# A change to a kernel

A Trainium2 kernel in Tile. Each change is traced through the code before it is run; then its result is given, and at the end why.

## The inputs

From the reference program:

~~~python
D_MODEL = 1024
BATCH = 1
SEQ = 1024
DEPTH = 2
N_MIXERS = 2
N_A_LAYERS = (DEPTH + N_MIXERS - 1) // N_MIXERS
N_B_LAYERS = DEPTH // N_MIXERS
D_FF = 4 * D_MODEL
RMS_EPS = 1e-6
ROPE_THETA = 10000.0
N_MOD = 6
D_RNN = 1280
LRU_BLOCKS = 5
LRU_BLOCK = D_RNN // LRU_BLOCKS
CONV_WIDTH = 4
LRU_C = 8.0
N_HEADS = 16
HEAD_DIM = D_MODEL // N_HEADS
KV_DIM = HEAD_DIM
IDX_HEADS = 8
IDX_DIM = 64
TOPK_MAX = 256
Q_BLOCK = 128
B_WIDTHS = (N_HEADS * HEAD_DIM, KV_DIM, KV_DIM, IDX_HEADS * IDX_DIM, IDX_DIM, IDX_HEADS)
B_IN = sum(B_WIDTHS)
B_SPLITS = tuple(int(v) for v in np.cumsum(B_WIDTHS)[:-1])
kernel_name = "hybrid_rglru_dsa_adaln_trunk"
_drawn_inputs = setup_inputs
def setup_inputs(seed: int = 0) -> dict:
    key = jax.random.key(seed)
    ks = iter(jax.random.split(key, 32))
    f32 = jnp.float32
    def nrm(shape, scale):
        return jax.random.normal(next(ks), shape, f32) * scale
    x = nrm((BATCH, SEQ, D_MODEL), 1.0)
    c = nrm((BATCH, D_MODEL), 1.0)
    norm_mix_g = 1.0 + nrm((DEPTH, D_MODEL), 0.02)
    norm_ffn_g = 1.0 + nrm((DEPTH, D_MODEL), 0.02)
    ada_w = nrm((DEPTH, D_MODEL, N_MOD * D_MODEL), D_MODEL ** -0.5)
    ada_b = nrm((DEPTH, N_MOD * D_MODEL), 0.01)
    a_w_in = nrm((N_A_LAYERS, D_MODEL, 2 * D_RNN), D_MODEL ** -0.5)
    a_conv_w = nrm((N_A_LAYERS, CONV_WIDTH, D_RNN), CONV_WIDTH ** -0.5)
    a_conv_b = nrm((N_A_LAYERS, D_RNN), 0.01)
    a_gate_r_w = nrm((N_A_LAYERS, LRU_BLOCKS, LRU_BLOCK, LRU_BLOCK), LRU_BLOCK ** -0.5)
    a_gate_r_b = nrm((N_A_LAYERS, D_RNN), 0.01)
    a_gate_i_w = nrm((N_A_LAYERS, LRU_BLOCKS, LRU_BLOCK, LRU_BLOCK), LRU_BLOCK ** -0.5)
    a_gate_i_b = nrm((N_A_LAYERS, D_RNN), 0.01)
    a_pow = jax.random.uniform(next(ks), (N_A_LAYERS, D_RNN), f32, 0.9, 0.999)
    s = a_pow ** (1.0 / LRU_C)
    a_lambda = jnp.log(s) - jnp.log1p(-s)
    a_w_out = nrm((N_A_LAYERS, D_RNN, D_MODEL), D_RNN ** -0.5)
    b_w_in = nrm((N_B_LAYERS, D_MODEL, B_IN), D_MODEL ** -0.5)
    b_q_norm_g = 1.0 + nrm((N_B_LAYERS, HEAD_DIM), 0.02)
    b_k_norm_g = 1.0 + nrm((N_B_LAYERS, KV_DIM), 0.02)
    b_w_out = nrm((N_B_LAYERS, N_HEADS * HEAD_DIM, D_MODEL), (N_HEADS * HEAD_DIM) ** -0.5)
    ffn_w1 = nrm((DEPTH, D_MODEL, D_FF), D_MODEL ** -0.5)
    ffn_w2 = nrm((DEPTH, D_FF, D_MODEL), D_FF ** -0.5)
    return {"x": x, "c": c, "norm_mix_g": norm_mix_g, "norm_ffn_g": norm_ffn_g,
            "ada_w": ada_w, "ada_b": ada_b, "a_w_in": a_w_in, "a_conv_w": a_conv_w,
            "a_conv_b": a_conv_b, "a_gate_r_w": a_gate_r_w, "a_gate_r_b": a_gate_r_b,
            "a_gate_i_w": a_gate_i_w, "a_gate_i_b": a_gate_i_b, "a_lambda": a_lambda,
            "a_w_out": a_w_out, "b_w_in": b_w_in, "b_q_norm_g": b_q_norm_g,
            "b_k_norm_g": b_k_norm_g, "b_w_out": b_w_out, "ffn_w1": ffn_w1, "ffn_w2": ffn_w2}
def setup_inputs(seed=0):
    import zlib
    import numpy as np
    out = dict(_drawn_inputs(seed))
    spreads = {}
    factors = {'norm_mix_g': 3.127,
     'norm_ffn_g': 3.694,
     'a_conv_b': 3.728,
     'a_gate_r_b': 8.0,
     'a_gate_i_b': 8.0,
     'b_q_norm_g': 24.32,
     'b_k_norm_g': 29.172}
    for name, (base, spread) in spreads.items():
        noise = np.random.default_rng([zlib.crc32(name.encode()), seed]).standard_normal(out[name].shape)
        drawn = base * np.exp(spread * noise) if base else spread * noise
        out[name] = __import__('jax').numpy.asarray(drawn.astype(out[name].dtype))
    for name, factor in factors.items():
        out[name] = (out[name] * factor).astype(out[name].dtype)
    return out
~~~

## The kernel

This version passes the check below. Parts that the changes do not touch are left out, as marked.

~~~python
from contextlib import ExitStack
import numpy as np
import concourse.bass as bass
import concourse.tile as tile
from concourse import mybir
from concourse.masks import make_identity
FT = mybir.dt.float32
FR = mybir.dt.float32r
BF = mybir.dt.bfloat16
I32 = mybir.dt.int32
AF = mybir.ActivationFunctionType
OP = mybir.AluOpType
AX = mybir.AxisListType
S = 1024
D = 1024
KT = 8
HT = 512
P = 128
FF = 4096
DR = 1280
NBLK = 5
EPS = 1e-6
NEG = -1e30
FLAG = -3e38
DEAD = -1e38
TOPK = 256
GELU_C = 0.7978845608028654
ROPE_INV = [
# ... lines 29 to 36 left out
INS = ["x", "c", "norm_mix_g", "norm_ffn_g", "ada_w", "ada_b", "a_w_in", "a_conv_w", "a_conv_b",
       "a_gate_r_w", "a_gate_r_b", "a_gate_i_w", "a_gate_i_b", "a_lambda", "a_w_out", "b_w_in",
       "b_q_norm_g", "b_k_norm_g", "b_w_out", "ffn_w1", "ffn_w2"]
class Norm:
    def __init__(self, T, h):
        self.T, self.h = T, h
    def sq(self, kt):
        T, nc = self.T, self.T.nc
        x = T.x[self.h, kt]
        if kt == 0:
            self.acc = T.nlong()
            nc.scalar.activation(self.acc, x, AF.Square)
        else:
            sq = T.nshort()
            nc.scalar.activation(sq, x, AF.Square)
            nc.vector.tensor_tensor(self.acc, self.acc, sq, op=OP.add)
    def sq_all(self):
        for kt in range(KT):
            self.sq(kt)
    def stat(self, sums=None):
        T, nc = self.T, self.T.nc
        if sums is None:
            sums = T.ps()[:, 0:4]
            for c in range(4):
                nc.tensor.matmul(sums[:, c:c + 1], self.acc[:, c * P:(c + 1) * P], T.ones[:, 0:1],
                                 start=True, stop=True)
        r = T.small([P, 4], "rs")
        nc.vector.tensor_scalar(r, sums, 1.0 / D, EPS, op0=OP.mult, op1=OP.add)
        r2 = T.small([P, 4], "rs")
        nc.gpsimd.tensor_tensor(r2, r, T.mhalf[:, 0:4], op=OP.pow)
        self.dg = T.nlong()
        for c in range(4):
            nc.vector.tensor_scalar(self.dg[:, c * P:(c + 1) * P], T.ident, r2[:, c:c + 1], None, op0=OP.mult)
    def bc(self, keep=None):
        T, nc = self.T, self.T.nc
        ps = T.ps() if keep is None else T.pd()[:, 0]
        nc.tensor.matmul(ps, T.ones, self.dg, start=True, stop=True)
        if keep is not None:
            self.rstd = keep
            nc.scalar.copy(self.rstd, ps)
        else:
            self.rstd = ps
    def apply1(self, kt, A, sh, first=False):
        T, nc = self.T, self.T.nc
        t = T.nshort()
# ... lines 82 to 86 left out
            nc.scalar.activation(t, t, AF.Identity, bias=b, scale=a)
            nc.vector.tensor_tensor(hl, t, hh.bitcast(FT), op=OP.subtract)
        else:
            nc.vector.tensor_tensor(t, T.x[self.h, kt], self.rstd, op=OP.mult)
            nc.vector.tensor_scalar(t, t, a, b, op0=OP.mult, op1=OP.add)
            nc.scalar.copy(hh, t)
            nc.gpsimd.tensor_tensor(hl, t, hh.bitcast(FT), op=OP.subtract)
        return hh, hl
    def apply(self, A, sh):
        return [self.apply1(kt, A, sh) for kt in range(KT)]
class FFN:
    NP = FF // 256
    def __init__(self, T, l, g2, hx, tail):
        self.T, self.l, self.g2, self.hx, self.tail = T, l, g2, hx, tail
        self.W1, self.W2, self.H = {}, {}, {}
    def load1(self, p):
        T, w1 = self.T, self.T.i["ffn_w1"]
        self.W1[p] = [T.weights(w1[self.l, q * 512:(q + 1) * 512, p * 256:(p + 1) * 256]
                                .rearrange("(k p) c -> p k c", p=P), [4, 256]) for q in range(2)]
    def load2(self, p, c):
        T, w2 = self.T, self.T.i["ffn_w2"]
        self.W2[p, c] = T.weights(w2[self.l, 2 * p * P:(2 * p + 2) * P, c * 512:(c + 1) * 512]
                                  .rearrange("(j p) c -> p j c", p=P), [2, 512])
    def f1(self, p, h, square="dve", mid={}):
        T, nc = self.T, self.T.nc
        pd = T.pd()
        for kt in range(KT):
            if kt in mid:
                mid[kt]()
            wh, wl = self.W1[p][kt // 4]
            for j in range(2):
                s = slice(j * P, (j + 1) * P)
                T.mm3(pd[:, j], (wh[:, kt % 4, s], wl[:, kt % 4, s]), self.hx[h][kt], kt == 0, kt == KT - 1)
        for j in range(2):
            r = T.tmp("r")
            nc.scalar.activation(r, pd[:, j], AF.Relu)
            if square == "dve":
                nc.vector.tensor_tensor(r, r, r, op=OP.mult)
            else:
                nc.scalar.activation(r, r, AF.Square)
            qh, ql = T.hidR(), T.hidR()
            nc.scalar.copy(qh, r)
            nc.any.tensor_tensor(ql, r, qh.bitcast(FT), op=OP.subtract)
            self.H[p, h, j] = (qh, ql)
            T.pump()
    def f2(self, ps_, h, m0=0, m1=KT, load=False):
        T, nc = self.T, self.T.nc
        kk = [(p, j) for p in ps_ for j in range(2)]
        for m in range(m0, m1):
            if load and m % 4 == 0:
                for p in ps_:
                    self.load2(p, m // 4)
            ps = T.ps()
            s = slice(m % 4 * P, (m % 4 + 1) * P)
            for k, (p, j) in enumerate(kk):
                wh, wl = self.W2[p, m // 4]
                T.mm3(ps, (wh[:, j, s], wl[:, j, s]), self.H[p, h, j], k == 0, k == len(kk) - 1)
            xt = T.x[h, m]
            nc.vector.scalar_tensor_tensor(xt, ps, self.g2[:, m:m + 1], xt, op0=OP.mult, op1=OP.add)
            if ps_[-1] == self.NP - 1:
                self.tail(h, m)
            T.pump()
    def single(self, h, p0=0, mid={}, done=0):
        NP = self.NP
        for p in range(p0, min(p0 + 4, NP)):
            if p >= p0 + done:
                self.load1(p)
                self.f1(p, h, "act", mid)
        for p in range(p0, NP, 2):
            self.f2([p, p + 1], h, load=True)
            for q in (p + 4, p + 5):
                if q < NP:
                    self.load1(q)
                    self.f1(q, h, "act", mid)
class Trunk:
    def __init__(self, ctx, tc, ins, out):
        self.ctx, self.tc, self.nc = ctx, tc, tc.nc
        self.i, self.out = ins, out
        nc = self.nc
        self.const = ctx.enter_context(tc.tile_pool(name="const", bufs=1))
        self.wp = ctx.enter_context(tc.tile_pool(name="wp", bufs=5))
        self.smp = ctx.enter_context(tc.tile_pool(name="smp", bufs=6))
        self.np = ctx.enter_context(tc.tile_pool(name="np", bufs=3))
        self.act = ctx.enter_context(tc.tile_pool(name="act", bufs=54))
        self.psum = ctx.enter_context(tc.tile_pool(name="psum", bufs=8, space=bass.MemoryType.PSUM))
        self.dram = ctx.enter_context(tc.tile_pool(name="dram", bufs=1, space=bass.MemoryType.DRAM))
        self.tp = None
        self.n = 0
        self.x, self.xd = {}, {}
        self.fill = []
        self.fillpe = []
        self.bg, self.rate, self.due = None, 1, 0
        self.lo = [1]
        self.ada_late = []
        self.ident = self.const.tile([P, P], FT, name="ident")
        make_identity(nc, self.ident)
        self.identR = self.const.tile([P, P], FR, name="identR")
        nc.vector.tensor_copy(self.identR, self.ident)
        self.ones = self.const.tile([P, P], FT, name="ones")
        nc.vector.memset(self.ones, 1.0)
        self.mhalf = self.const.tile([P, 32], FT, name="mhalf")
        nc.vector.memset(self.mhalf, -0.5)
    def nm(self, s):
        self.n += 1
        return f"{s}{self.n}"
    def ps(self):
        return self.psum.tile([P, 512], FT, name=self.nm("ps"), tag="ps", bufs=4)
    def pd(self):
        return self.psum.tile([P, 2, 512], FT, name=self.nm("pd"), tag="pd", bufs=2)
    def tile(self):
        return self.act.tile([P, HT], FT, name=self.nm("a"), tag="a")
    def tileR(self):
        return self.act.tile([P, HT], FR, name=self.nm("a"), tag="a")
    def tmp(self, s="t"):
        return self.tp.tile([P, HT], FT, name=self.nm(s), tag="t")
    def tmpR(self, s="t"):
        return self.tp.tile([P, HT], FR, name=self.nm(s), tag="t")
    def nlong(self):
        return self.np.tile([P, HT], FT, name=self.nm("nl"), tag="nl", bufs=4)
    def nshort(self):
        return self.np.tile([P, HT], FT, name=self.nm("ns"), tag="ns")
    def hidR(self):
        return self.tmpR("hid") if self.layer == 0 or self.hidpool else self.tileR()
    def small(self, shape, tag):
        return self.smp.tile(shape, FT, name=self.nm(tag), tag=tag)
    def pepump(self, n=1):
        for _ in range(n):
            if self.fillpe:
                self.fillpe.pop(0)()
    def mix(self, w=1):
        self.due += w * self.rate
        while self.due >= 1 and self.bg is not None:
            self.due -= 1
            if next(self.bg, self) is self:
                self.bg = None
    def finish(self):
        for _ in self.bg or ():
            pass
        self.bg = None
    def pump(self, n=1):
        for _ in range(n):
            if self.fill:
                self.fill.pop(0)()
    def drain(self):
        while self.fill:
            self.fill.pop(0)()
    def weights(self, srcs, shape):
        nc = self.nc
        raw = self.wp.tile([P] + shape, FT, name=self.nm("raw"), tag="raw", bufs=3)
        if not isinstance(srcs, list):
            srcs = [(Ellipsis, srcs)]
        for idx, src in srcs:
            nc.sync.dma_start(raw if idx is Ellipsis else raw[idx], src)
        wh = self.wp.tile([P] + shape, FR, name=self.nm("wh"), tag="wh")
        wl = self.wp.tile([P] + shape, FR, name=self.nm("wl"), tag="wl")
        nc.scalar.copy(wh, raw)
        self.lo.append(self.lo.pop(0))
        eng = nc.gpsimd if self.lo[-1] else nc.vector
        eng.tensor_tensor(wl, raw, wh.bitcast(FT), op=OP.subtract)
        return wh, wl
    def mm3(self, out, w, x, start, stop):
        pe = self.nc.tensor
        (wh, wl), (xh, xl) = w, x
        pe.matmul(out, wh, xh, start=start, stop=False)
        pe.matmul(out, wh, xl, start=False, stop=False)
        pe.matmul(out, wl, xh, start=False, stop=stop)
    def params(self):
        nc, i = self.nc, self.i
        self.col = self.const.tile([P, 224], FT, name="col")
# ... lines 256 to 262 left out
        q.dma_start(t2[32:72, 0:P], i["a_conv_w"].rearrange("l w (k p) -> (l w k) p", p=P))
        for a, n in enumerate(["a_conv_b", "a_gate_r_b", "a_gate_i_b", "a_lambda"]):
            q.dma_start(t2[72 + 10 * a:82 + 10 * a, 0:P], i[n].rearrange("l (k p) -> (l k) p", p=P))
        ps = self.ps()
# ... lines 267 to 269 left out
        nc.vector.tensor_copy(col[:, 0:216], ps[:, 0:216])
        self.ada_b = lambda l, j: col[:, 8 + l * 48 + j * 8:8 + l * 48 + j * 8 + 8]
        self.gmix = lambda l: col[:, 104 + l * 8:112 + l * 8]
        self.gffn = lambda l: col[:, 120 + l * 8:128 + l * 8]
        self.convw = lambda w, k: col[:, 136 + w * 10 + k:137 + w * 10 + k]
        self.convb = lambda k: col[:, 176 + k:177 + k]
        th = self.small([P, 8], "th")
        nc.scalar.activation(th, col[:, 0:8], AF.Tanh, scale=0.5)
        self.cond = self.const.tile([P, 8], FT, name="cond")
        nc.vector.scalar_tensor_tensor(self.cond, th, 1.0, col[:, 0:8], op0=OP.add, op1=OP.mult)
        nc.vector.tensor_scalar(self.cond, self.cond, 0.5, None, op0=OP.mult)
    def lru_params(self):
        nc, col = self.nc, self.col
        hb = self.const.tile([P, 20], FT, name="hb")
        nc.vector.tensor_scalar(hb, col[:, 186:206], 0.5, None, op0=OP.mult)
        self.hbr = lambda k: hb[:, k:k + 1]
        self.hbi = lambda k: hb[:, 10 + k:11 + k]
        lam = col[:, 206:216]
        v = nc.vector
# ... lines 289 to 303 left out
        sp = self.const.tile([P, 20], FT, name="sp")
# ... lines 305 to 307 left out
        v.tensor_scalar(sp[:, 10:20], acc, -4.0, None, op0=OP.mult)
        self.sp = lambda k: sp[:, k:k + 1]
        self.nsp = lambda k: sp[:, 10 + k:11 + k]
    def ada_fill(self, chunks):
        todo = []
        for c in chunks:
            macs, fin = self.ada(*c)
            todo += macs[:3] + self.ada_late + macs[3:]
            self.ada_late = [fin]
        self.fill += todo + [lambda: None] * 3 + self.ada_late
        self.ada_late = []
    def ada(self, l, j, gain=None):
        nc = self.nc
        m = self.const.tile([P, KT], FT, name=f"mod{l}{j}")
        self.mod[l, j] = m
        st = {}
        def mac(k):
            if k == 0:
                st["acc"] = [self.tile(), self.tile()]
            s = self.cond[:, k:k + 1]
            for c in range(2):
                r = self.tile()
# ... lines 330 to 336 left out
        def fin():
            t = self.small([P, KT], "adat")
            for c in range(2):
                ps = self.ps()
# ... lines 341 to 346 left out
            else:
                t2 = self.small([P, KT], "adat")
                nc.vector.tensor_tensor(t2, t, self.ada_b(l, j), op=OP.add)
                nc.vector.scalar_tensor_tensor(m, t2, 1.0, gain, op0=OP.add, op1=OP.mult)
        return [lambda k=k: mac(k) for k in range(KT)], fin
    def load_x(self, h, pool):
        tk = {}
        for t in range(4):
            r = (h * 4 + t) * P
            tk[t] = pool.tile([P, D], FT, name=self.nm("st"), tag="st")
            self.nc.sync.dma_start(tk[t], self.i["x"][0, r:r + P])
        return lambda t, kt: tk[t] if kt is None else tk[t][:, kt * P:(kt + 1) * P]
    def turn_x(self, h, tk):
        nc = self.nc
        for kt in range(KT):
            ps = self.ps()
            for t in range(4):
                nc.tensor.transpose(ps[:, t * P:(t + 1) * P], tk(t, kt), self.ident)
            self.x[h, kt] = self.tile()
            nc.vector.tensor_copy(self.x[h, kt], ps)
    def startup(self, pool, norm, normb):
        nc, V, A = self.nc, self.nc.vector, self.nc.scalar
        A0 = self.mod[0, 1] = self.const.tile([P, KT], FT, name="mod01")
        S0 = self.mod[0, 0] = self.const.tile([P, KT], FT, name="mod00")
        def raw():
            return pool.tile([P, D], FT, name=self.nm("st"), tag="st")
# ... lines 373 to 378 left out
        self.turn_x(0, tk)
        norm.stat(ss)
        norm.bc(keep=self.nlong())
        pd = [self.pd(), self.pd()]
        acc = [pd[0][:, 0], pd[0][:, 1], pd[1][:, 0], pd[1][:, 1], self.ps(), self.ps()]
        wt, ad = {}, {}
        def load(kt):
            c0 = kt * P
            a = []
            for k in (0, 4):
                r = raw()
                rv = r.rearrange("p (k e c) -> p k e c", k=4, e=2)
                for e, j in enumerate((1, 0)):
                    nc.sync.dma_start(rv[:, :, e], self.i["ada_w"][0, k * P:(k + 4) * P, j * D + c0:j * D + c0 + P]
                                      .rearrange("(k p) c -> p k c", p=P))
                a.append(r)
            ad[kt] = a
            w = raw()
            for q, f in enumerate((0, DR, 256)):
                nc.sync.dma_start(w[:, q * 256:(q + 1) * 256], self.i["a_w_in"][0, c0:c0 + P, f:f + 256])
            wt[kt] = w
        sums = {}
        def mac(kt):
            s = pool.tile([P, 2 * P], FT, name=self.nm("ma"), tag="ma", bufs=2)
            for k in range(KT):
                c = self.cond[:, k:k + 1]
                v = ad[kt][k // 4][:, (k % 4) * 256:(k % 4 + 1) * 256]
                if k == 0:
                    V.tensor_scalar(s, v, c, None, op0=OP.mult)
                else:
                    V.scalar_tensor_tensor(s, v, c, s, op0=OP.mult, op1=OP.add)
            sums[kt] = s
        def cols(kt):
            ps = self.ps()
            for e in range(2):
                nc.tensor.transpose(ps[:, e * P:(e + 1) * P], sums[kt][:, e * P:(e + 1) * P], self.ident)
            t = self.small([P, 2], "mt")
            V.tensor_reduce(t, ps[:, 0:256].rearrange("p (e k) -> p e k", e=2), axis=AX.X, op=OP.add)
            k = slice(kt, kt + 1)
            V.tensor_tensor(S0[:, k], t[:, 1:2], self.ada_b(0, 0)[:, k], op=OP.add)
            t2 = self.small([P, 1], "mt2")
            V.tensor_tensor(t2, t[:, 0:1], self.ada_b(0, 1)[:, k], op=OP.add)
            V.scalar_tensor_tensor(A0[:, k], t2, 1.0, self.gmix(0)[:, k], op0=OP.add, op1=OP.mult)
        h = []
        for kt in range(KT):
            load(kt)
        mac(0)
        cols(0)
        for kt in range(KT):
            h.append(norm.apply1(kt, A0, S0, first=True))
            wh = self.wp.tile([P, 768], FR, name=self.nm("wh"), tag="wh")
            wl = self.wp.tile([P, 768], FR, name=self.nm("wl"), tag="wl")
            A.copy(wh, wt[kt][:, 0:768])
            nc.gpsimd.tensor_tensor(wl, wt[kt][:, 0:768], wh.bitcast(FT), op=OP.subtract)
            if kt + 1 < KT:
                mac(kt + 1)
            for f in range(6):
                if f == 3 and kt + 1 < KT:
                    cols(kt + 1)
                s = slice(f * P, (f + 1) * P)
                self.mm3(acc[f], (wh[:, s], wl[:, s]), h[kt], kt == 0, kt == KT - 1)
        tk = self.load_x(1, pool)
        ss = self.small([P, 4], "rs")
        for t in range(4):
            A.activation(raw(), tk(t, None), AF.Square, accum_out=ss[:, t:t + 1])
        self.turn_x(1, tk)
        normb.stat(ss)
        return h, (acc[0:2], acc[2:4], acc[4:6])
    def mixer0(self, hx, g1, tail, first, plan):
# ... lines 448 to 450 left out
        halo = self.const.tile([P, 10, 3], FT, name="halo")
        last = self.const.tile([P, 10], FT, name="hlast")
        def wcols(c0):
            return [self.weights(w_in[0, q * 512:(q + 1) * 512, c0:c0 + 256].rearrange("(k p) c -> p k c", p=P),
                                 [4, 256]) for q in range(2)]
        def proj(W, h):
            pd = self.pd()
            pss = [pd[:, 0], pd[:, 1]]
            for kt in range(KT):
                wh, wl = W[kt // 4]
                for j in range(2):
                    s = slice(j * P, (j + 1) * P)
                    self.mm3(pss[j], (wh[:, kt % 4, s], wl[:, kt % 4, s]), hx[h][kt], kt == 0, kt == KT - 1)
            return pss
        def conv(u, h, pss=None):
# ... lines 466 to 485 left out
        def gate(u, h, pss=None):
            pss = pss or proj(wcols(DR + u * 256), h)
            for j in range(2):
                s = self.tmp("g2")
                A.activation(s, pss[j], AF.Square)
                V.tensor_scalar(s, s, 0.044715, 1.0, op0=OP.mult, op1=OP.add)
                V.tensor_tensor(s, s, pss[j], op=OP.mult)
                A.activation(s, s, AF.Tanh, scale=GELU_C)
                V.scalar_tensor_tensor(s, s, 1.0, pss[j], op0=OP.add, op1=OP.mult)
                gt[u, j] = s
# ... lines 496 to 534 left out
        def oproj(u, h):
            W = [self.weights(w_out[0, (2 * u + j) * P:(2 * u + j + 1) * P, :], [D]) for j in range(2)]
            for m in range(KT):
                ps = self.ps()
                s = slice(m * P, (m + 1) * P)
                for j in range(2):
                    wh, wl = W[j]
                    self.mm3(ps, (wh[:, s], wl[:, s]), Y[u, h, j], j == 0, j == 1)
                xt = self.x[h, m]
                V.scalar_tensor_tensor(xt, ps, g1()[:, m:m + 1], xt, op0=OP.mult, op1=OP.add)
                if u == NBLK - 1:
                    tail(h, m)
        conv(0, 0, first[0])
        gate(0, 0, first[1])
        conv(1, 0, first[2])
        for k, step in enumerate(plan):
            if callable(step):
                step()
            else:
                {"c": conv, "g": gate, "l": lru, "o": oproj}[step[0]](int(step[1]), int(step[2]))
            self.pump(2 if k < 3 else 1)
    def l1_consts(self):
        nc, pool = self.nc, self.l1p
        self.K = [[self.tileR()] for k in range(4)]
        self.Vt = pool.tile([P, 8, P], FR, name="Vt")
        self.wi = pool.tile([P, 8, 8], FT, name="wi")
        self.qtab = [pool.tile([P, 8, 64], FT, name=f"qtab{k}") for k in range(2)]
        cm = pool.tile([P, 256], BF, name="cm")
        nc.gpsimd.memset(cm, 0.0)
        nc.gpsimd.affine_select(cm[:, 128:256], cm[:, 128:256], pattern=[[-1, P]], base=0, channel_multiplier=1,
                                compare_op=OP.is_ge, fill=NEG)
        self.mask = {0: cm[:, 128:256], 1: cm}
        self.rstd_b = pool.tile([P, HT], FT, name="rstd_b")
        self.ktab = {}
        gq = pool.tile([P, 64], FT, name="gq")
        gk = pool.tile([P, 64], FT, name="gk")
# ... lines 571 to 574 left out
        def load_base():
            base = [self.tile(), self.tile()]
            for b, n in zip(base, ("rope_c", "rope_s")):
                nc.scalar.dma_start(b.rearrange("p (t d) -> p t d", d=64),
                                    self.i[n].rearrange("(t p) d -> p t d", p=P))
            return base
        def fold(dst, b, g, k, t0, n):
            bv = b.rearrange("p (t d) -> p t d", d=64)[:, t0:t0 + n]
            if k == 0:
                gb = g.rearrange("p (o d) -> p o d", o=1).to_broadcast([P, n, 64])
                nc.vector.tensor_tensor(dst, bv, gb, op=OP.mult)
            else:
                for e in range(2):
                    gb = g[:, 32 - 32 * e:64 - 32 * e].rearrange("p (o d) -> p o d", o=1).to_broadcast([P, n, 32])
                    s = slice(32 * e, 32 * e + 32)
                    nc.vector.tensor_tensor(dst[:, :, s], bv[:, :, s], gb, op=OP.mult)
        def ktabs(h, base):
            for k in range(2):
                t = self.tile()
                tv = t.rearrange("p (t e d) -> p t e d", t=4, e=2)
                fold(tv[:, :, 0], base[k], gk, k, 4 * h, 4)
                nc.gpsimd.tensor_copy(tv[:, :, 1], base[k].rearrange("p (t d) -> p t d", d=64)[:, 4 * h:4 * h + 4])
                self.ktab[k, h] = tv
        def second_half():
            for k in self.K:
                k.append(self.tileR())
            ktabs(1, load_base())
        self.second_half = second_half
# ... lines 603 to 606 left out
    def rope(self, x, C, Sn, n):
        V = self.nc.vector
        s = self.tile()[:, 0:n * 64].rearrange("p (n d) -> p n d", d=64)
        V.tensor_tensor(s[:, :, 0:32], x[:, :, 32:64], Sn[:, :, 0:32], op=OP.mult)
        V.tensor_tensor(s[:, :, 32:64], x[:, :, 0:32], Sn[:, :, 32:64], op=OP.mult)
        V.tensor_tensor(x, x, C, op=OP.mult)
        V.tensor_tensor(x, x, s, op=OP.add)
        return x
    def proj_tok(self, hx, t, W, n):
        ps = self.ps()
# ... lines 617 to 627 left out
    def b_cols(self, pieces):
        n = sum(b - a for a, b in pieces)
        W = []
        for q in range(4):
            srcs, o = [], 0
            for a, b in pieces:
                src = self.i["b_w_in"][0, q * 256:(q + 1) * 256, a:b].rearrange("(k p) c -> p k c", p=P)
                srcs.append(((slice(None), slice(None), slice(o, o + b - a)), src))
                o += b - a
            W.append(self.weights(srcs, [2, n]))
        return W, n
    def rstd_cols(self, ss, n, div):
        V = self.nc.vector
        r, y, t = (self.small([P, n], "rq") for _ in range(3))
        V.tensor_scalar(r, ss, 1.0 / div, EPS, op0=OP.mult, op1=OP.add)
        yi = y.bitcast(I32)
        V.tensor_scalar(yi, r.bitcast(I32), 1, None, op0=OP.arith_shift_right)
        V.tensor_scalar(yi, yi, -1, 0x5F3759DF, op0=OP.mult, op1=OP.add)
        for _ in range(3):
            V.scalar_tensor_tensor(t, y, -0.5, y, op0=OP.mult, op1=OP.mult)
            V.tensor_tensor(t, t, r, op=OP.mult)
            V.scalar_tensor_tensor(y, t, 1.5, y, op0=OP.add, op1=OP.mult)
        return y
    def split_heads(self, r, nh, parity):
        nc = self.nc
        out = []
        for g in range(nh // 4):
            rv = r.rearrange("p (i e) d -> p e i d", e=2)[:, g] if parity else r[:, 4 * g:4 * g + 4]
            z = self.tileR()
            zv = z.rearrange("p (i e) -> p i e", i=4)
            nc.scalar.copy(zv[:, :, 0:64], rv)
            nc.gpsimd.tensor_tensor(zv[:, :, 64:128], rv, zv[:, :, 0:64].bitcast(FT), op=OP.subtract)
            out.append(z)
        return out
    def turn4(self, z, dst):
        nc = self.nc
        ps = self.ps()
        for b in range(4):
            nc.tensor.transpose(ps.bitcast(FR)[:, b * P:(b + 1) * P], z[:, b * P:(b + 1) * P], self.identR)
        if isinstance(dst, list):
            for b in range(4):
                nc.scalar.copy(dst[b], ps[:, b * P:(b + 1) * P])
        else:
            nc.scalar.copy(dst, ps)
    def kv_steps(self, h, hx):
        nc, V, A, G = self.nc, self.nc.vector, self.nc.scalar, self.nc.gpsimd
        W = []
        def step(t):
            if not W:
                W.extend(self.b_cols([(1024, 1280), (1664, 1736)]))
            ps = yield from self.proj_tok(hx, t, *W)
            A.copy(self.Vt[:, t, 0:64], ps[:, 64:128])
            V.tensor_tensor(self.Vt[:, t, 64:128], ps[:, 64:128], self.Vt[:, t, 0:64].bitcast(FT), op=OP.subtract)
            V.tensor_scalar(self.wi[:, t], ps[:, 320:328], 8.0 ** -0.5 * 0.125, None, op0=OP.mult)
            if t >= 2:
                self.qi[t] = self.tile()
                A.copy(self.qi[t][:, 0:128], ps[:, 128:256])
            kk = self.smp.tile([P, 2, 64], FT, name=self.nm("kk"), tag="kk", bufs=2)
            ss = self.small([P, 1], "ss")
            A.activation(kk[:, 0], ps[:, 0:64], AF.Square, accum_out=ss)
            rs = self.rstd_cols(ss, 1, 64)
            A.copy(kk[:, 1], ps[:, 256:320])
            A.activation(kk[:, 0], ps[:, 0:64], AF.Identity, scale=rs)
            r = self.rope(kk, self.ktab[0, h][:, t % 4], self.ktab[1, h][:, t % 4], 2)
            z = self.tileR()
            zv = z.rearrange("p (l e u d) -> p l e u d", l=2, e=2, u=2)
            for u in range(2):
                A.copy(zv[:, 0, :, u], r)
                G.tensor_tensor(zv[:, 1, :, u], r, zv[:, 0, :, u].bitcast(FT), op=OP.subtract)
            dst = [k[t // 4][:, (t % 4) * P:(t % 4 + 1) * P] for k in self.K]
            return [lambda: self.turn4(z, dst)]
        return [lambda t=t: step(t) for t in range(4 * h, 4 * h + 4)]
    def qi_steps(self, h, hx):
        A = self.nc.scalar
        W = []
        def step(t):
            if not W:
                W.extend(self.b_cols([(1280, 1664)]))
            ps = yield from self.proj_tok(hx, t, *W)
            A.copy(self.qi[t][:, 128:512], ps[:, 0:384])
            Ci = self.ktab[0, h][:, t % 4, 1:2].to_broadcast([P, 8, 64])
            Si = self.ktab[1, h][:, t % 4, 1:2].to_broadcast([P, 8, 64])
            r = self.rope(self.qi[t].rearrange("p (n d) -> p n d", d=64), Ci, Si, 8)
            zs = self.split_heads(r, 8, False)
            self.qiT[t] = [self.tileR(), self.tileR()]
            return [lambda z=z, d=d: self.turn4(z, d) for z, d in zip(zs, self.qiT[t])]
        return [lambda t=t: step(t) for t in range(max(2, 4 * h), 4 * h + 4)]
    def q_group(self, h, g, hx):
        nc, V, A, pe = self.nc, self.nc.vector, self.nc.scalar, self.nc.tensor
        W, _ = self.b_cols([(512 * g, 512 * g + 512)])
        ps = [self.ps() for _ in range(4)]
        for kt in range(KT):
            hh, hl = hx[kt]
            a, b = W[kt // 2][0][:, kt % 2], W[kt // 2][1][:, kt % 2]
            for t in range(4):
                s = slice(t * P, (t + 1) * P)
                pe.matmul(ps[t], hh[:, s], a, start=kt == 0, stop=False)
                pe.matmul(ps[t], hh[:, s], b, start=False, stop=False)
                pe.matmul(ps[t], hl[:, s], a, start=False, stop=kt == KT - 1)
            yield
        ss = self.small([P, 32], "ssq")
        q = []
# ... lines 730 to 735 left out
        for t in range(4):
            T = 4 * h + t
# ... lines 738 to 740 left out
            r = self.rope(q[t], self.qtab[0][:, T:T + 1].to_broadcast([P, 8, 64]),
                          self.qtab[1][:, T:T + 1].to_broadcast([P, 8, 64]), 8)
            zs = self.split_heads(r, 8, True)
            for p in range(2):
                self.qT[T, g, p] = self.tileR()
            def turn(p, T=T, zs=zs):
                self.turn4(zs[p], self.qT[T, g, p])
                self.turned.add((T, g, p))
            out.append([lambda p=p, turn=turn: turn(p) for p in range(2)])
        return out
    def idx_steps(self, t):
        nc, V, A = self.nc, self.nc.vector, self.nc.scalar
        L = (t + 1) * P
        def step(hd):
            if hd == 0:
                self.sc[t] = self.scp.tile([P, L], FT, name=f"sc{t}")
            sc = self.sc[t]
            q = self.qiT[t][hd // 4][:, (hd % 4) * P:(hd % 4 + 1) * P]
            ps = self.ps2(L)
            for c0 in range(0, L, 512):
                n = min(512, L - c0)
                nc.tensor.matmul(ps[:, c0:c0 + n], q, self.K[1][c0 // 512][:, 0:n], start=True, stop=False)
                nc.tensor.matmul(ps[:, c0:c0 + n], q, self.K[3][c0 // 512][:, 0:n], start=False, stop=True)
            w = self.wi[:, t, hd:hd + 1]
            if hd == 0:
                V.tensor_scalar(sc, ps[:, 0:L], 0.0, w, op0=OP.max, op1=OP.mult)
            else:
                for c0 in range(0, L, 512):
                    n = min(512, L - c0)
                    r = self.tmp("ir")
                    A.activation(r[:, 0:n], ps[:, c0:c0 + n], AF.Relu)
                    V.scalar_tensor_tensor(sc[:, c0:c0 + n], r[:, 0:n], w, sc[:, c0:c0 + n], op0=OP.mult, op1=OP.add)
            if hd == 7:
                nc.gpsimd.affine_select(sc[:, t * P:L], sc[:, t * P:L], pattern=[[-1, P]], base=0,
                                        channel_multiplier=1, compare_op=OP.is_ge, fill=DEAD)
        return [lambda hd=hd: step(hd) for hd in range(8)]
    def ps2(self, L):
        return self.ps() if L <= 512 else self.pd().rearrange("p a b -> p (a b)")
    def topk_steps(self, t):
        nc, V = self.nc, self.nc.vector
        sc = self.sc[t]
        L = (t + 1) * P
        self.mask[t] = sc
        def step():
            m8 = self.small([P, 8], "m8")
            V.max(m8, sc)
            V.match_replace(sc, m8, sc, FLAG)
        def fin():
            V.tensor_scalar(sc, sc, 2 * DEAD, NEG, op0=OP.is_gt, op1=OP.mult)
        return [step] * (TOPK // 8) + [fin]
    def attention(self, h, before=None):
        nc, V, A, G, pe = self.nc, self.nc.vector, self.nc.scalar, self.nc.gpsimd, self.nc.tensor
        units = [(t, g, p) for g in range(2) for t in range(4 * h, 4 * h + 4) for p in range(2)]
        O = {}
        self.OT = [(self.tileR(), self.tileR()) for _ in range(KT)]
        st = {}
        wide = h == 1
        slots = 10 if wide else 8
        step = 1 if wide else 2
        heads = [(u, i) for u in units for i in range(0, 4, step)]
        def qk(u, i0):
            t, g, p = u
            L = (t + 1) * P
            mk = self.mask[t]
            if i0 == 0 and before:
                before(u)
            while u not in self.turned:
                self.turn_next()
            pd = self.pd()
            mx = self.small([P, step], "mx")
            sl = []
            for e in range(step):
# ... lines 813 to 815 left out
                for c0 in range(0, L, 512):
                    n = min(512, L - c0)
                    pe.matmul(ps[:, c0:c0 + n], q, self.K[0][c0 // 512][:, 0:n], start=True, stop=False)
                    pe.matmul(ps[:, c0:c0 + n], q, self.K[2][c0 // 512][:, 0:n], start=False, stop=True)
                if wide:
                    s = self.wp.tile([P, S], FT, name=self.nm("s"), tag=("wh", "wl")[i % 2])
# ... lines 822 to 839 left out
        def turn(u, kt):
            ps = self.ps()
            for i in range(4):
                pe.transpose(ps[:, i * P:(i + 1) * P], st[u, i][:, kt * P:(kt + 1) * P], self.ident)
            ph, pl = self.np.tile([P, HT], FR, name=self.nm("nl"), tag="nl", bufs=4), self.tmpR("pl")
            A.copy(ph, ps)
            V.tensor_tensor(pl, ps, ph.bitcast(FT), op=OP.subtract)
            st[u, "p", kt] = (ph, pl)
        def pv(u, kt):
# ... lines 849 to 851 left out
            ps = st[u, "pv"]
            ph, pl = st.pop((u, "p", kt))
            pe.matmul(ps, self.Vt[:, kt], ph, start=kt == 0, stop=False)
            pe.matmul(ps, self.Vt[:, kt], pl, start=False, stop=kt == t)
            if kt < t:
                return
            if p == 0:
                O[t, g] = self.tile()
# ... lines 860 to 869 left out
        def cost(u):
            return 4 if wide or u[0] >= 2 else u[0] + 1
        done, live, self.units = 0, 0.0, 0
        pvq = []
        for k, u in enumerate(units):
            nk = u[0] + 1
            for kt in range(nk):
                want = 4 * k + 4 * kt / nk + 6 if wide else len(heads) * step
                while done * step < want and done < len(heads) and live + cost(heads[done][0]) * step / 4 <= slots:
                    live += cost(heads[done][0]) * step / 4
                    qk(*heads[done])
                    done += 1
                    self.mix(step / 2)
                turn(u, kt)
                self.mix()
                pvq.append((u, kt))
                if len(pvq) > 2:
                    pv(*pvq.pop(0))
                    self.mix()
            live -= cost(u)
            self.units = k + 1
            self.pump()
        while pvq:
            pv(*pvq.pop(0))
    def out_weights(self, g, ch):
        return [self.weights(self.i["b_w_out"][0, q * 256:(q + 1) * 256, ch * 512:(ch + 1) * 512]
                             .rearrange("(k p) c -> p k c", p=P), [2, 512]) for q in (2 * g, 2 * g + 1)]
    def proj_out(self, h, g1, g, tail=None):
        for ch in range(2):
            W = self.out_weights(g, ch)
            for mi in range(4):
                m = 4 * ch + mi
                ps = self.ps()
                s = slice(mi * P, (mi + 1) * P)
                for k in range(4):
                    wh, wl = W[k // 2]
                    self.mm3(ps, (wh[:, k % 2, s], wl[:, k % 2, s]), self.OT[4 * g + k], k == 0, k == 3)
                    yield
                xt = self.x[h, m]
                self.nc.vector.scalar_tensor_tensor(xt, ps, g1[:, m:m + 1], xt, op0=OP.mult, op1=OP.add)
                if tail:
                    tail(h, m)
    def spill(self, h, m):
        if (h, m) not in self.xd:
            self.xd[h, m] = self.dram.tile([P, HT], FT, name=f"xd{h}{m}")
        self.nc.sync.dma_start(self.xd[h, m], self.x[h, m])
    def reload(self, h):
        for m in range(KT):
            self.x[h, m] = self.tile()
            self.nc.sync.dma_start(self.x[h, m], self.xd[h, m])
    def store(self, h):
        nc = self.nc
        for t in range(4):
            for c in range(2):
                ps = self.ps()
                for b in range(4):
                    nc.tensor.transpose(ps[:, b * P:(b + 1) * P], self.x[h, 4 * c + b][:, t * P:(t + 1) * P],
                                        self.ident)
                o = self.tmp("o")
                (nc.scalar.copy if (t + c) % 2 else nc.vector.tensor_copy)(o, ps)
                r = h * 4 + t
                (nc.scalar if h == 0 else nc.sync).dma_start(
                    self.out[0, r * P:(r + 1) * P, c * 512:(c + 1) * 512], o)
    def run(self):
        tc = self.tc
        mod = self.mod = {}
        N = {}
        hm, hf = {}, {}
        def pool(st, name, bufs):
            return st.enter_context(tc.tile_pool(name=name, bufs=bufs))
        def sqs(key):
            def tail(h, m):
                if m == 0:
                    N[key, h] = Norm(self, h)
                N[key, h].sq(m)
            return tail
        def none(h, m):
            pass
        turns = []
        def steps(fs, lag=2):
            run(feed(fs, lag))
        def run(gen):
            for _ in gen:
                pass
        def feed_q(h, g, hx):
            turns.extend((yield from self.q_group(h, g, hx)))
        def feed(fs, lag=2):
            for f in fs:
                turns.append((yield from f()))
                while len(turns) > lag:
                    turn_next()
                yield
        def turn_next():
            for g in turns.pop(0):
                g()
        def flush():
            while turns:
                turn_next()
        self.turn_next, self.turned = turn_next, set()
        NJ = 8
        sq1 = sqs("m1")
        def tail(h, m):
            sq1(h, m)
            self.spill(h, m)
        self.layer = 0
        N["m0", 0], N["m0", 1] = Norm(self, 0), Norm(self, 1)
        with ExitStack() as st:
            hm[0], first = self.startup(pool(st, "start", 9), N["m0", 0], N["m0", 1])
        F = FFN(self, 0, None, hf, None)
        with ExitStack() as st:
            self.tp = pool(st, "tmp0", 19)
            self.lru_params()
            macs, fin = self.ada(0, 2)
            self.fill += macs + [fin]
            self.ada_fill([(0, 4, self.gffn(0)), (0, 3), (0, 5)])
            self.pump(4)
            def nB():
                N["m0", 1].bc()
                hm[1] = N["m0", 1].apply(mod[0, 1], mod[0, 0])
            def nA():
                N["f0", 0].bc()
                hf[0] = N["f0", 0].apply(mod[0, 4], mod[0, 3])
            def f1(p):
                self.drain()
                F.load1(p)
                F.f1(p, 0)
            def f1b():
                def bcB():
                    N["f0", 1].bc()
                    hf[1] = N["f0", 1].apply(mod[0, 4], mod[0, 3])
                F.load1(1)
                F.f1(1, 0, mid={4: lambda: N["f0", 1].stat(), 6: bcB})
            plan = ["g10", "l00", "l10", "c20", "o00", "g20", "o10", "l20",
                    "c30", "g30", "o20", "l30", nB, "c40", "g40", "o30", "l40",
                    "c01", "g01", "o40", "l01", "c11", "g11", "o01", "l11", "c21", "g21", "o11", "l21",
                    lambda: N["f0", 0].stat(), "c31", "g31", "c41", "o21", "l31", "g41", "l41", nA, "o31",
                    lambda: f1(0), "o41", f1b]
            self.mixer0(hm, lambda: mod[0, 2], sqs("f0"), first, plan)
            self.drain()
            F.g2, F.tail = mod[0, 5], tail
            self.ada_fill([(1, 1, self.gmix(1)), (1, 0), (1, 2), (1, 4, self.gffn(1)), (1, 3), (1, 5)])
            F.load2(0, 0), F.load2(0, 1)
            F.f1(0, 1), F.f1(1, 1)
            for p in range(NJ):
                if p:
                    F.load2(p, 0), F.load2(p, 1)
                for h in range(2):
                    F.f2([p], h)
                if p + 2 < NJ:
                    F.load1(p + 2)
                    F.f1(p + 2, 0), F.f1(p + 2, 1)
            self.drain()
            F.single(0, NJ)
        self.layer = 1
        l1 = self.ctx.enter_context(ExitStack())
        self.l1p = pool(l1, "l1", 1)
        self.scp = self.l1p
        with ExitStack() as st:
            self.tp = pool(st, "tmpt", 12)
            self.hidpool = self.tp
            self.qi, self.qiT, self.qT, self.sc = {}, {}, {}, {}
            hm[0] = []
            def start():
                N["m1", 0].bc()
                hm[0] += N["m1", 0].apply(mod[1, 1], mod[1, 0])
                self.l1_consts()
            def idx(t):
                flush()
                for f in self.idx_steps(t):
                    f()
                self.fill += self.topk_steps(t)
            N["m1", 0].stat()
            F.load1(NJ)
            F.f1(NJ, 1)
            start()
            blocks = [lambda: steps(self.kv_steps(0, hm[0]), 4),
                      lambda: (flush(), steps(self.qi_steps(0, hm[0]), 4)),
                      lambda: idx(2), lambda: idx(3), lambda: None,
                      lambda: (flush(), run(feed_q(0, 0, hm[0])))]
            for p in range(NJ, F.NP):
                if p + 1 < F.NP:
                    F.load1(p + 1)
                    F.f1(p + 1, 1)
                F.load2(p, 0), F.load2(p, 1)
                F.f2([p], 1)
                if blocks:
                    blocks.pop(0)()
            self.hidpool = None
            self.lo = [1, 0]
            N["m1", 1].stat()
            for k, _ in enumerate(feed_q(0, 1, hm[0])):
                if k == 3:
                    N["m1", 1].bc(keep=self.rstd_b)
                    hm[1] = N["m1", 1].apply(mod[1, 1], mod[1, 0])
                    self.second_half()
            self.drain()
            def background():
                yield from feed(self.kv_steps(1, hm[1]), 2)
                yield from feed(self.qi_steps(1, hm[1]), 2)
                flush()
                self.reload(0)
                while self.units < 8 + 1:
                    yield
                yield from self.proj_out(0, mod[1, 2], 0)
            self.bg, self.rate = background(), 1
            self.attention(0)
            self.finish()
            flush()
        with ExitStack() as st:
            self.scp = pool(st, "sc", 1)
            self.tp = pool(st, "tmp1", 5)
            self.lo = [0]
            run(self.proj_out(0, mod[1, 2], 1, sqs("f1")))
            N["f1", 0].stat()
            idx(4), idx(5)
            N["f1", 0].bc()
            hf[0] = N["f1", 0].apply(mod[1, 4], mod[1, 3])
            idx(6), idx(7)
            def tail1(h, m):
                if m == 0:
                    self.reload(1)
                if m == 3:
                    hm[2] = N["m1", 1].apply(mod[1, 1], mod[1, 0])
            self.lo = [1]
            FFN(self, 1, mod[1, 5], hf, tail1).single(0)
            self.lo = [1, 0]
            run(feed_q(1, 0, hm[2]))
            run(feed_q(1, 1, hm[2]))
            self.lo = [1]
            self.store(0)
            flush()
            def before(u):
                t = u[0]
                while len(self.fill) > 33 * (7 - t):
                    self.pump()
            self.attention(1, before)
            self.reload(1)
            run(self.proj_out(1, mod[1, 2], 0))
            run(self.proj_out(1, mod[1, 2], 1, sqs("f1")))
            N["f1", 1].stat()
            N["f1", 1].bc()
            hf[1] = N["f1", 1].apply(mod[1, 4], mod[1, 3])
            FFN(self, 1, mod[1, 5], hf, none).single(1)
            self.store(1)
def _rope_tables():
    ang = np.arange(S, dtype=np.float32)[:, None] * np.asarray(ROPE_INV, dtype=np.float32)[None, :]
    c, s = np.cos(ang.astype(np.float64)), np.sin(ang.astype(np.float64))
    return (np.concatenate([c, c], axis=1).astype(np.float32),
            np.concatenate([-s, s], axis=1).astype(np.float32))
def build(nc, aps, out):
    with tile.TileContext(nc) as tc:
        with ExitStack() as ctx:
            Trunk(ctx, tc, aps, out).run()
def kernel(**inputs):
    import concourse.bacc as _bacc
    from concourse.bass_utils import run_bass_kernel_spmd as _run
    nc = _bacc.Bacc("TRN2", target_bir_lowering=False, num_devices=1, dynamic_dma_scratch_size=1024)
    cos, sin = _rope_tables()
    arrays, aps = {}, {}
    for name in INS + ["rope_c", "rope_s"]:
        a = np.ascontiguousarray({"rope_c": cos, "rope_s": sin}[name] if name.startswith("rope") else inputs[name])
        arrays[f"in_{name}_dram"] = a
        aps[name] = nc.dram_tensor(f"in_{name}_dram", a.shape, mybir.dt.from_np(a.dtype), kind="ExternalInput").ap()
    out = nc.dram_tensor("out_0_dram", (1, S, D), FT, kind="ExternalOutput").ap()
    build(nc, aps, out)
    r = _run(nc, [arrays], core_ids=[0])
    return r.results[0]["out_0_dram"]
~~~

## The check

Each version is built for the chip and then run in the instruction-level simulator with its race detector on. The run must end, and the outputs must be finite and agree with the reference within bounds. A version can fail by a data race, a semaphore race, a deadlock, NaN or inf, wrong values, a read of memory that it has not written, or a refusal by the build. The simulator fills memory that was never written with NaN and refuses most reads of bytes that still belong to an earlier tile. Tile gives a tile its slot at its first write; tiles of one tag take their slots in the order in which the code first writes them, while other ready work may be reordered; a deadlock over slots is found when the kernel is built.

## Change 1, to the kernel above

~~~diff
--- before.py
+++ after.py
@@ -129,10 +129,13 @@
             nc.any.tensor_tensor(ql, r, qh.bitcast(FT), op=OP.subtract)
             self.H[p, h, j] = (qh, ql)
             T.pump()
-    def f2(self, ps_, h, m0=0, m1=KT, load=False):
+    def f2(self, ps_, h, load=False):
+        for _ in self.f2_steps(ps_, h, load):
+            pass
+    def f2_steps(self, ps_, h, load=False):
         T, nc = self.T, self.T.nc
         kk = [(p, j) for p in ps_ for j in range(2)]
-        for m in range(m0, m1):
+        for m in range(KT):
             if load and m % 4 == 0:
                 for p in ps_:
                     self.load2(p, m // 4)
@@ -146,18 +149,18 @@
             if ps_[-1] == self.NP - 1:
                 self.tail(h, m)
             T.pump()
-    def single(self, h, p0=0, mid={}, done=0):
+            yield
+    def single(self, h, p0=0, p1=NP):
         NP = self.NP
         for p in range(p0, min(p0 + 4, NP)):
-            if p >= p0 + done:
-                self.load1(p)
-                self.f1(p, h, "act", mid)
-        for p in range(p0, NP, 2):
+            self.load1(p)
+            self.f1(p, h, "act")
+        for p in range(p0, p1, 2):
             self.f2([p, p + 1], h, load=True)
             for q in (p + 4, p + 5):
                 if q < NP:
                     self.load1(q)
-                    self.f1(q, h, "act", mid)
+                    self.f1(q, h, "act")
 class Trunk:
     def __init__(self, ctx, tc, ins, out):
         self.ctx, self.tc, self.nc = ctx, tc, tc.nc
@@ -1046,24 +1049,28 @@
                       lambda: (flush(), steps(self.qi_steps(0, hm[0]), 4)),
                       lambda: idx(2), lambda: idx(3), lambda: None,
                       lambda: (flush(), run(feed_q(0, 0, hm[0])))]
-            for p in range(NJ, F.NP):
-                if p + 1 < F.NP:
-                    F.load1(p + 1)
-                    F.f1(p + 1, 1)
-                F.load2(p, 0), F.load2(p, 1)
-                F.f2([p], 1)
+            for p in range(NJ, F.NP - 1):
+                F.load1(p + 1)
+                F.f1(p + 1, 1)
+                if p < F.NP - 2:
+                    F.load2(p, 0), F.load2(p, 1)
+                    F.f2([p], 1)
                 if blocks:
                     blocks.pop(0)()
             self.hidpool = None
             self.lo = [1, 0]
-            N["m1", 1].stat()
-            for k, _ in enumerate(feed_q(0, 1, hm[0])):
-                if k == 3:
-                    N["m1", 1].bc(keep=self.rstd_b)
-                    hm[1] = N["m1", 1].apply(mod[1, 1], mod[1, 0])
-                    self.second_half()
+            run(feed_q(0, 1, hm[0]))
             self.drain()
             def background():
+                for p in (F.NP - 2, F.NP - 1):
+                    F.load2(p, 0), F.load2(p, 1)
+                    yield from F.f2_steps([p], 1)
+                N["m1", 1].stat()
+                for _ in range(4):
+                    yield
+                N["m1", 1].bc(keep=self.rstd_b)
+                hm[1] = N["m1", 1].apply(mod[1, 1], mod[1, 0])
+                self.second_half()
                 yield from feed(self.kv_steps(1, hm[1]), 2)
                 yield from feed(self.qi_steps(1, hm[1]), 2)
                 flush()
@@ -1079,36 +1086,47 @@
             self.scp = pool(st, "sc", 1)
             self.tp = pool(st, "tmp1", 5)
             self.lo = [0]
-            run(self.proj_out(0, mod[1, 2], 1, sqs("f1")))
+            heads = []
+            for t in (4, 5):
+                heads += self.idx_steps(t) + [lambda t=t: self.fill.extend(self.topk_steps(t))]
+            for k, _ in enumerate(self.proj_out(0, mod[1, 2], 1, sqs("f1"))):
+                if k % 2 and heads:
+                    heads.pop(0)()
+                    self.pump()
+            while heads:
+                heads.pop(0)()
             N["f1", 0].stat()
-            idx(4), idx(5)
+            idx(6)
             N["f1", 0].bc()
             hf[0] = N["f1", 0].apply(mod[1, 4], mod[1, 3])
-            idx(6), idx(7)
+            idx(7)
             def tail1(h, m):
-                if m == 0:
-                    self.reload(1)
-                if m == 3:
-                    hm[2] = N["m1", 1].apply(mod[1, 1], mod[1, 0])
+                pass
             self.lo = [1]
-            FFN(self, 1, mod[1, 5], hf, tail1).single(0)
+            F = FFN(self, 1, mod[1, 5], hf, tail1)
+            F.single(0, 0, F.NP - 2)
+            self.reload(1)
+            hm[2] = N["m1", 1].apply(mod[1, 1], mod[1, 0])
             self.lo = [1, 0]
             run(feed_q(1, 0, hm[2]))
             run(feed_q(1, 1, hm[2]))
             self.lo = [1]
-            self.store(0)
-            flush()
             def before(u):
                 t = u[0]
                 while len(self.fill) > 33 * (7 - t):
                     self.pump()
+            for p in (F.NP - 2, F.NP - 1):
+                F.load2(p, 0), F.load2(p, 1)
+            self.bg, self.rate = F.f2_steps([F.NP - 2, F.NP - 1], 0), 1
             self.attention(1, before)
+            self.finish()
             self.reload(1)
             run(self.proj_out(1, mod[1, 2], 0))
             run(self.proj_out(1, mod[1, 2], 1, sqs("f1")))
             N["f1", 1].stat()
             N["f1", 1].bc()
             hf[1] = N["f1", 1].apply(mod[1, 4], mod[1, 3])
+            self.store(0)
             FFN(self, 1, mod[1, 5], hf, none).single(1)
             self.store(1)
 def _rope_tables():
~~~

### Trace

1. Diff, in order.
   - `f2` now wraps the generator `f2_steps`, which yields after each `m`. It touches tag `ps`, `H`, `W2` and `x[h,m]`.
   - `single` takes `p1=NP` and loses `mid` and `done`.
   - Layer-0 tail loop: `range(NJ, F.NP - 1)`. Pairs 14 and 15 of `f2` for h=1 move into `background()`, along with `stat`, `bc`, `apply` and `second_half`.
   - Proj_out(0, g=1) is interleaved with idx heads 4 and 5. `idx(6)` now precedes `bc`, and `idx(7)` follows `apply`.
   - Layer-1 h=0: `single(0, 0, 14)`, then `reload(1)`, `hm[2]`, both `feed_q`, four `load2` (wp tags raw/wh/wl), and `f2_steps([14,15],0)` as background of `attention(1)`.
   - `flush()` is dropped and `store(0)` moves behind `hf[1]`.

2. Names. `p1=NP` is evaluated in the class body after `NP = FF // 256`, so it is 16. `F.single(0, NJ)` still runs f1 for 8..11 and then f2 pairs 8..15. No printed call uses `m0`, `m1`, `mid` on `single`, or `done`. `F` is rebound later in `run`, and `background` closes over it, but `self.finish()` exhausts that generator first.

3. Layer-0 loop by hand. p=8: load1(9), f1(9), load2(8), f2([8]), block 0. p=13: f1(14), f2([13]), block 5. p=14: f1(15), with f2 skipped by `if p < F.NP - 2`. f1(8) ran before the loop, so all of 8..15 get f1. f2 covers 8..13 here and 14, 15 in `background`. Six blocks fit seven trips. No pair is lost or doubled.

4. Who writes `N["m1", 1]`? `tail(h, m)` fires when `ps_[-1] == self.NP - 1`, now inside `yield from F.f2_steps([15], 1)`. At m=0 it creates the Norm, and every m spills `xd[1,m]`. `N["m1", 1].stat()` comes after the generator ends. `hm[1]`, `K[.][1]` and `ktab[.,1]` are set before `self.kv_steps(1, hm[1])` is evaluated. `attention(0)` has L at most 512, so it reads only `K[.][0]`. Closed.

5. Tag `nl` (4 slots) in `attention(0)`. The acc created at m=0 of pair 15 takes one slot, then `dg` takes one until `bc`. `turn` takes a `ph` from the same tag, and `if len(pvq) > 2` bounds live ones at three. 1 + 3 = 4. `dg` needs `r2`, which needs the acc's last read, so acc's slot can be recycled. The four waiting yields hold only `dg`. Closed, with no spare slot.

6. Tag `t` in pool `tmpt` (12 slots). H[14,1] and H[15,1] are `hidR` tiles from `self.hidpool`, 8 slots, and they now outlive `feed_q(0, 1)`. Does that starve later users?
   - The allocations of `q` in q_group and of the narrow `s` in attention are in lines left out. q_group also works in `tmp1` with 5 slots; here 4 stay free. Whether any of its tiles use this tag cannot be read.
   - For attention, assume the worst, that narrow `s` tiles live here. The live bound 8 admits 9 `qk` calls first: t=0 costs 1+1, t=1 costs 2+2, and half of t=2 costs 2. Each does `mix(1)`, so nine background steps run: all eight m of pair 14, then m=0 of pair 15. H[14] is freed by work that takes `ps` and weight tiles but none of tag `t`, while `qk` takes `pd` and, for a turn, `ps`.
   - H[15] goes at step 16. Steps 10 and 11 follow the two t=0 turns, 12 the next qk, and 13..16 the t=1 turns and first pvs. In that stretch a turn may hold a `ps` slot waiting for `pl`. That is at most two turns plus one `pv`, leaving a fourth slot for `f2`. Progress exists.

7. Tag `a` (54) in `attention(0)`. When `hm[1]` is written: K 4, x[1] 8, hm[1] 16, and about 19 for the unturned/turned q tiles plus OT (each unit frees one, and the first p=1 unit of a group adds its eight OT tiles) = 47, plus O temporaries. `apply` is the last reader of x[1], which frees 8 before K's second half (4), the tables (2) and `base` (2) must fit. From there it matches the old load: 8 + 2 + 16 + about 19 = about 45, before qi and qiT. Closed.

8. Interleaved heads. `proj_out` yields 2*4*4 = 32 times, so 16 entries run on odd k and the two left run after. The entry after eight heads calls `topk_steps(t)` once `self.sc[t]` exists. By the `flush()` inside `background()` qiT is turned. The open accumulation tile is tag `ps`; heads with L=640 or 768 use `pd`, so no bank is shared. `fill` receives 4, 5, 6, 7 in order, which is what `before` counts on.

9. `reload(1)` at its new place: K 4, x[0] 8, H of pairs 14 and 15 8, x[1] 8, hm[2] 16 = 44. Both f1 calls for 14 and 15 ran at p=10 of `single`, so hf[0] is dead. During `feed_q(1,0)` x[1] is gone: 36, plus 8 `z` tiles = 44, plus a rope scratch in passing. In group 1, hm[2] frees 16 once the matmuls finish. Closed. `N["m1",1].rstd` is `rstd_b` in pool `l1`, still live.

10. Removed `flush()`. `turns` holds eight entries, t=4..7 for g=0 then g=1, the order of `units`. `while u not in self.turned: self.turn_next()` turns each before `qk` reads it. Each `z` gives way to one `qT`. Closed.

11. Weights against `s` in `attention(1)`. Four `load2` hold 4 of 5 `wh` and 4 of 5 `wl`. The wide `s` tiles use the same tags. Is there a cycle?
   - With `due` near 0: heads i=0 and i=1 take the fifth wh and wl; m=0 follows. i=2 and i=3 block, and m=1 follows. The first two heads of the next unit queue, and m=2 follows.
   - Then `turn(u,0)` takes one `ps` slot at its first transpose, which reads head 0 and is ready. It stalls on head 2. `self.mix()` gives m=3, which takes another of the four `ps` slots and needs neither `s` nor `pd`. After m=3, W2[14,0] and W2[15,0] are free, so two wh and two wl serve heads 2, 3 and the next unit's two.
   - Head 7 of the stream wants a sixth wh. It waits for m=7 or for the first unit's end. kt=1 gives m=4; kt=2 gives about m=5, 6, 7. Neither path depends on head 7. No cycle.
   - If `due` carried over large, the first `mix` runs all eight m, which is easier.

12. H and x[0] here. H[14,0] and H[15,0] are tag `a`: K 4 + x[0] 8 + H 8 + q/OT 16 = 36. After attention: x[0] 8, OT 16, x[1] 8 = 32. With hf[1], after OT is spent: 32. `store(0)` then frees 8 before `single(1)` adds 16 H tiles. `store(0)` reads x[0] after `self.finish()`, so all eight m of the last pairs have been added.

13. Operands. `f2_steps` issues the same instructions as before, and the new callers change the order and, under `self.lo = [1, 0]`, the engine of some `wl` subtractions. Every transfer through `xd` is a tile with tracked access. No new engine or memory pairing appears.

14. Weighing. No value is read before it is produced, and no printed count exceeds its slots. The riskiest new access is the wide `s` tile in slots held by the preloaded W2. It closes on `self.mix()` after `turn(u, kt)`, which issues m=3 with a free `ps` slot. The residual risk is a build deadlock over tag `t` or `a` through lines left out in q_group and attention. A pass is forecast.

Verdict before the run: it passes the check (chance of passing: 80 in 100).

### Result

The version passed the check.

## Why change 1 passed

A near version deadlocked:

~~~text
DeadlockException: Deadlock detected!
Tile wh3430_16307 (needed by I-16309, InstTensorCopy from kernel.py::245) is waiting for a slot of tag 'wh' of pool 'wp' (bufs=5); all of that tag's slots are held by s3367_16104, s3387_16163, s3401_16210, s3419_16281, wh3427_16301.
Tile raw4171_18730 (needed by I-18731, InstDMACopy from kernel.py::242) is waiting for a slot of tag 'raw' of pool 'wp' (bufs=3); all of that tag's slots are held by raw3429_16305, raw4161_18662, raw4164_18668.
[cut]
~~~

From that version to this one:

~~~diff
--- before.py
+++ after.py
@@ -1116,5 +1116,7 @@
                 while len(self.fill) > 33 * (7 - t):
                     self.pump()
-            self.bg, self.rate = F.f2_steps([F.NP - 2, F.NP - 1], 0, True), 1
+            for p in (F.NP - 2, F.NP - 1):
+                F.load2(p, 0), F.load2(p, 1)
+            self.bg, self.rate = F.f2_steps([F.NP - 2, F.NP - 1], 0), 1
             self.attention(1, before)
             self.finish()
~~~

The tightest place is `attention(1)`. Wide heads take `s` tiles from tags `wh` and `wl`, 5 slots each, while layer 1's last two FFN pairs run as `self.bg`. In the passing version the four `load2` calls finish before `self.attention(1, before)`, so no weight tile queues behind an `s`. After m=3 the two c=0 weights free their slots, and m=4 to m=7 find their weights already loaded.

The near version passed `load=True`, so `if load and m % 4 == 0` loaded again at m=4. With little carried `due`, that comes after `turn(u, 1)`, when heads 0, 2, 4 and 6 hold four `wh` slots. This matches the message: four `s` tiles and `wh3427`, with `wh3430` waiting. Its wait ends only when the first unit's turns are complete.

The closing link is likely, since the message does not name `ps`. m=4, m=5 and m=6 can each take a `ps` slot with the first pair's weights, and the open `pv` sum holds the fourth, so `turn(u, 3)` gets none.

The rule comes from the message and from Tile's slot order: a tile waits until a holder is released, and tiles of one tag are first written in code order. A cycle found at build gives no program.

On a chip. No chip run of this version is shown, and a pass in the simulator leaves that open.

The trace in hindsight. The forecast was right. Step 11 decided it: it picked the shared `wh` and `wl` tags, which is where the near version stuck, and the preloaded W2. One detail in it is false. "Head 7 of the stream wants a sixth wh": counting from 0 as that step does, it is head 6; head 7 is odd and takes `wl`. Its "kt=2 gives about m=5, 6, 7" holds with `due` near 0: m=5 follows the `qk` of head 7, m=6 the turn and m=7 the `pv`. The argument survives the slip, since the first unit's turns need only the first unit's heads.

Steps 6 and 9 rested partly on left-out lines of `q_group` and `attention`. The result settles their doubts about tags `t` and `a` for this build, as well as the low-`due` assumption's outcome.

To carry over. When work that loads weights moves into the background of a loop whose own tiles share the weights' tag, check whether a load can come mid-loop behind held slots, and whether its waiting consumers can take the PSUM slots the loop needs to release them.
